# A change to a kernel

A Trainium2 kernel in Tile for eight cores. Each change is traced through the code before it is run; then its result is given, and at the end why.

## The inputs

From the reference program:

~~~python
D_MODEL = 2048
BATCH = 1
SEQ = 256
DEPTH = 1
D_MIX = D_MODEL
D_FOX = D_MIX // 2
D_HGRN = D_MIX - D_FOX
FOX_HEADS = 8
FOX_HEAD_DIM = D_FOX // FOX_HEADS
HGRN_EXPAND = 128
HGRN_HEADS = D_HGRN // HGRN_EXPAND
HGRN_DV = D_HGRN // HGRN_HEADS
D_FF = 5632
CONV_WIDTH = 3
PLE_DIM = 256
Q_BLOCK = 128
CHUNK = 64
EPS = 1e-6
OFF_FOX_K = D_FOX
OFF_FOX_V = 2 * D_FOX
OFF_FOX_F = 3 * D_FOX
OFF_HG_Q = OFF_FOX_F + FOX_HEADS
OFF_HG_F = OFF_HG_Q + D_HGRN
OFF_HG_I = OFF_HG_F + D_HGRN
OFF_HG_G = OFF_HG_I + D_HGRN
N_IN = OFF_HG_G + D_HGRN
kernel_name = 'fox_hgrn2_parallel_hybrid_block'
_drawn_inputs = setup_float32
def setup_float32(seed: int = 0) -> dict:
    key = jax.random.key(0)
    ks = jax.random.split(key, 20)
    f32 = jnp.float32
    def nrm(k, shape, fan_in):
        return jax.random.normal(k, shape, f32) * fan_in ** -0.5
    def gain(k, shape):
        return 1.0 + 0.01 * jax.random.normal(k, shape, f32)
    return {
        'x': jax.random.normal(ks[0], (BATCH, SEQ, D_MODEL), f32),
        'p': jax.random.normal(ks[1], (DEPTH, BATCH, SEQ, PLE_DIM), f32),
        'g_mix_pre': gain(ks[2], (DEPTH, D_MODEL)),
        'w_in': nrm(ks[3], (DEPTH, D_MODEL, N_IN), D_MODEL),
        'b_fox_f': jax.random.uniform(ks[4], (DEPTH, FOX_HEADS), f32, minval=1.0, maxval=4.0),
        'w_hgrn_lb': 0.1 * jax.random.normal(ks[5], (DEPTH, D_HGRN), f32),
        'g_hgrn_out': gain(ks[6], (DEPTH, HGRN_DV)),
        'w_out': nrm(ks[7], (DEPTH, D_MIX, D_MODEL), D_MIX),
        'g_mix_post': gain(ks[8], (DEPTH, D_MODEL)),
        'g_ffn_pre': gain(ks[9], (DEPTH, D_MODEL)),
        'w_up': nrm(ks[10], (DEPTH, D_MODEL, 2 * D_FF), D_MODEL),
        'conv_w': nrm(ks[11], (DEPTH, CONV_WIDTH, 2 * D_FF), CONV_WIDTH),
        'conv_b': 0.01 * jax.random.normal(ks[12], (DEPTH, 2 * D_FF), f32),
        'w_down': nrm(ks[13], (DEPTH, D_FF, D_MODEL), D_FF),
        'g_ffn_post': gain(ks[14], (DEPTH, D_MODEL)),
        'g_ple_in': gain(ks[15], (DEPTH, D_MODEL)),
        'w_ple_gate': nrm(ks[16], (DEPTH, D_MODEL, D_MODEL), D_MODEL),
        'w_ple_proj': nrm(ks[17], (DEPTH, PLE_DIM, D_MODEL), PLE_DIM),
        'g_ple_post': gain(ks[18], (DEPTH, D_MODEL)),
    }
def setup_float32(seed=0):
    import zlib
    import numpy as np
    out = dict(_drawn_inputs(seed))
    spreads = {}
    factors = {'g_mix_pre': 3.495,
     'g_hgrn_out': 34.377,
     'g_mix_post': 35.768,
     'g_ffn_pre': 40.4,
     'conv_b': 41.867,
     'g_ffn_post': 184.293,
     'g_ple_in': 175.018,
     'g_ple_post': 200.0}
    for name, (base, spread) in spreads.items():
        noise = np.random.default_rng([zlib.crc32(name.encode()), seed]).standard_normal(out[name].shape)
        drawn = base * np.exp(spread * noise) if base else spread * noise
        out[name] = __import__('jax').numpy.asarray(drawn.astype(out[name].dtype))
    for name, factor in factors.items():
        out[name] = (out[name] * factor).astype(out[name].dtype)
    return out
def setup_inputs():
    return {k: jnp.asarray(v).astype(jnp.bfloat16) for k, v in setup_float32(0).items()}
~~~

## The kernel

This version passes the check below.

~~~python
import numpy as np
import concourse.bass as bass
from concourse import mybir
from concourse.libnrt import PhysicalAddress, get_dma_mask_from_physical, logical_to_physical_core_id
ACTF = mybir.ActivationFunctionType
ALU = mybir.AluOpType
AX = mybir.AxisListType
BF = mybir.dt.bfloat16
HF = mybir.dt.float16
F32 = mybir.dt.float32
EPS = 1e-6
D = 2048
G8 = [list(range(8))]
HS = (64, 32, 16, 8, 4, 2, 1)
def input_shard_spec():
    a = ("core_a", "core_b", "hbm")
    return {
        "x": (None, None, "hbm"),
        "w_in": (None, "hbm", None),
        "g_mix_pre": (None, "hbm"),
        "w_out": (None, None, a),
        "w_down": (None, a, None),
        "w_ple_gate": (None, None, a),
        "w_ple_proj": (None, None, a),
        "g_mix_post": (None, a),
        "g_ffn_pre": (None, a),
        "g_ffn_post": (None, a),
        "g_ple_in": (None, a),
        "g_ple_post": (None, a),
    }
def _constants():
    t = np.arange(128)
    s = t[:, None]
    cols = [s > t]
    for h in HS:
        mid = t - t % (2 * h) + h - 1
        lower = (t % (2 * h)) < h
        cols.append(np.where(lower, (s > t) & (s <= mid), (s > mid) & (s <= t)))
    cols.append(s <= t)
    s32, t32 = np.arange(128)[:, None] % 32, np.arange(32)[None, :]
    for h in HS[2:]:
        same = (s32 // (2 * h)) == (t32 // (2 * h))
        cols.append(same & (s32 % (2 * h) < h) & (t32 % (2 * h) >= h))
    cols.append(s32 == t32)
    cols.append(np.where(s < t, -1e30, 0.0))
    return np.concatenate(cols, axis=1).astype(mybir.dt.np(BF))
def kernel(tc, ins, outs):
    nc = tc.nc
    pid = nc.sync.partition_id()
    E = mybir.EngineType
    with (
        tc.sbuf_pool(name="sb", bufs=1) as sb,
        tc.sbuf_pool(name="wk", bufs=2) as wk,
        tc.psum_pool(name="ps", bufs=1) as pp,
        tc.manual_schedule(engines={E.PE, E.Activation, E.DVE, E.Pool, E.SP}),
    ):
        _body(tc, nc, ins, outs, pid, sb, wk, pp)
def _body(tc, nc, ins, outs, pid, sb, wk, pp):
    act, vec, pool, pe, sp = nc.scalar, nc.vector, nc.gpsimd, nc.tensor, nc.sync
    share = {"fs00": "Yh0", "fs01": "Yf0", "fs10": "Yh1", "fs11": "Yf1", "fr00": "w_k", "fr01": "w_hg",
             "fr10": "w_v", "fr11": "x", "HP00": "w_hf", "HP01": "w_if", "HP10": "w_hq", "HP11": "w_q", "OT0": "EK", "OT1": "EQ", "HG": "EB",  "w_mx": "hT",
             "w_g": "w_o", "aT0": "prod", "uc0": "cst", "cb0": "snd0", "cb1": "snd1", "cb2": "snd2",
             "mg_m0": "r_hf", "mg_m1": "r_hq", "h_m0": "gg", "h_m1": "ge", "mg_f0": "r_k", "mg_f1": "r_hg",
             "h_f0": "r_v", "h_f1": "r_if", "t_z0": "gs", "t_z1": "ro", "u_z0": "r_q", "u_z1": "rB", "z0": "zt", "z1": "ab",
             "r2B0": "qT", "r2B1": "kT", "xs": "diag", "hs0": "lf", "hs1": "kk", "di": "ja0", "t_q": "t_hq", "t_k": "t_hq", "t_hg": "t_hq"}
    def S(name, shape, dt=BF):
        return sb.tile(shape, dt, name=name, tag=share.get(name, name))
    def W(name, shape, dt=BF):
        return wk.tile(shape, dt, name=name)
    def P(bank, name, shape, dt=F32):
        return pp.tile(shape, dt, name=name, tag=f"b{bank}")
    def mm(out, lhsT, rhs, start, stop):
        return pe.matmul(out, lhsT, rhs, start=start, stop=stop, skip_group_check=True)
    def after(inst, other):
        tc.add_manual_dep(inst.ins, other.ins.name,
                          mybir.DependencyInfo(mybir.DependencyClass.Sync, mybir.DependencyReason.DATA),
                          reason="placed by hand")
    epst = S("epst", [128, 1], F32)
    vec.memset(epst[:], EPS)
    def rsqrt(out, ssum, n):
        act.activation(out, ssum, ACTF.Ln, scale=1.0 / n, bias=epst[:])
        act.activation(out, out, ACTF.Exp, scale=-0.5)
    pair = pid // 2
    x = S("x", [128, 2, 1024])
    xsrc = ins["x"][0].rearrange("(a p) f -> p a f", p=128)
    for a in range(2):
        act.dma_start(out=x[:, a, :], in_=xsrc[:, a, :])
    act.preload_act_table_set("natural_log_exp_and_others")
    gv = S("gv", [13, 128])
    sp.dma_start(out=gv[0:8, :], in_=ins["g_mix_pre"][0].rearrange("(k f) -> k f", f=128))
    const = nc.inline_tensor(_constants(), name="mix_consts")
    cst = S("cst", list(const.shape))
    c_seg = cst[:, 0:1024]
    c_pre = cst[:, 1024:1152]
    c_msk = cst[:, 1152:1344]
    c_cau = cst[:, 1344:1472]
    win = ins["w_in"][0].rearrange("(kt p) n -> p kt n", p=128)
    def load_in(name, off, gate=None, n=256):
        t = S(name, [128, 8, n])
        d = sp.dma_start(out=t[:, :, 0:256], in_=win[:, :, bass.ds(pair * 256 + off, 256)])
        if gate is not None:
            after(d, gate)
        return t
    w_hf = load_in("w_hf", 4104)
    w_hq = load_in("w_hq", 3080)
    mine = {e: e.partition_id() % 2 for e in (act, vec)}
    other = {e: (e.partition_id() + 1) % 2 for e in (act, vec)}
    ident = S("ident", [128, 128])
    pool.memset(ident[:], 1.0)
    pool.affine_select(ident[:], ident[:], pattern=[[1, 128]], base=0, channel_multiplier=-1,
                       compare_op=ALU.is_equal, fill=0.0)
    identf = S("identf", [128, 128], F32)
    pool.tensor_copy(identf[:], ident[:])
    identh = S("identh", [128, 128], HF)
    pool.tensor_copy(identh[:], ident[:])
    onec = S("onec", [128, 256])
    pool.memset(onec[:], 1.0)
    c_one = onec[:, 0:128]
    onef = S("onef", [128, 128], F32)
    pool.memset(onef[:], 1.0)
    def warm(bank, n):
        pw = P(bank, "pwarm", [128, 256])
        for _ in range(n):
            mm(pw[:], c_one, onec[:], True, True)
    AT = S("AT", [128, 2, 128], HF)
    pool.memset(AT[:], 0.0)
    Yh = [S(f"Yh{b}", [128, 8, 128], HF) for b in range(2)]
    Yf = [S(f"Yf{b}", [128, 8, 128], HF) for b in range(2)]
    STm = [S(f"STm{b}", [128, 8, 3], F32) for b in range(2)]
    H = [[S(f"H{b}{m}", [128, 8, 128], HF) for m in range(2)] for b in range(2)]
    fs = [[S(f"fs{b}{p}", [128, 8, 128]) for p in range(2)] for b in range(2)]
    def gather(cc, sem, dst, src):
        send(cc, sem, dst, src)()
    def send(cc, sem, dst, src):
        inc = cc.remote_dma_broadcast_einops(dst, src, remote_sem=sem, repeat="R p f -> S p R f")
        return lambda: cc.wait_inc(sem, inc, acquire=[dst])
    names = ("ss", "hf", "hq", "if", "q", "k", "hg", "v")
    xc = S("xc", [128, 2, 2, 256])
    width = {"ss": 2, "if": 258}
    recv = {n: S("r_" + n, [128, width.get(n, 256)], F32) for n in names}
    flat = [t[:] for t in Yh + Yf] + [STm[0][:], STm[1][:], H[0][0][:], H[1][0][:]] + [recv[n][:] for n in names] + [xc[:, 1], H[0][1][:], H[1][1][:]]
    with tc.collective(replica_groups=G8, shared_outs=flat, sems=len(flat)) as cc:
        def sendbuf(n):
            w = width.get(n, 256)
            return sb.tile([128, w], F32, name="s_" + n, tag=f"snd{names.index(n) % 3}")
        def swap(n, src):
            sem = cc.sems[8 + names.index(n)]
            for arm in tc.SwitchCoreId([mybir.EngineType.Pool], n=128):
                dst = logical_to_physical_core_id(arm.logical ^ 1, arm.node_id_4, trn_type="TRN2")
                pa = PhysicalAddress.from_phys(dst)
                cc.remote_dma(recv[n][:], src[:], remote_sem=sem, pid=pa.pnc, routing_id=pa.rid,
                              dma_engine_mask=get_dma_mask_from_physical(arm.pa.phys, dst))
            cc.wait_inc(sem, 16, acquire=[recv[n][:]])
        def swap_x(sem):
            for arm in tc.SwitchCoreId([mybir.EngineType.Pool], n=128):
                rank = arm.logical % 8
                dst = logical_to_physical_core_id(arm.logical ^ 1, arm.node_id_4, trn_type="TRN2")
                pa = PhysicalAddress.from_phys(dst)
                c = 256 * ((rank ^ 1) % 4)
                for h in range(2):
                    cc.remote_dma(xc[:, 1, h], x[:, h, c : c + 256], remote_sem=sem, pid=pa.pnc, routing_id=pa.rid,
                                  dma_engine_mask=get_dma_mask_from_physical(arm.pa.phys, dst))
            cc.wait_inc(sem, 32, acquire=[xc[:, 1]])
        ss = S("ss", [128, 2, 2], F32)
        s0 = S("s0", [128, 2], F32)
        rx = S("rx", [128, 2], F32)
        warm(5, 9)
        pg = P(6, "pg", [128, 8], BF)
        pe.transpose(pg[:], gv[0:8, :], ident[0:8, 0:8])
        gT = S("gT", [128, 8], F32)
        hT_ = S("hT", [128, 8, 256], HF)
        hT = [hT_[:, k, :] for k in range(8)]
        ptx = [P(g, f"ptx{g}", [128, 4, 128], BF) for g in range(4)]
        def evac(g):
            a, k0 = g // 2, 4 * (g % 2)
            o = hT_[:, k0 : k0 + 4, 128 * a : 128 * a + 128]
            if g != 1:
                vec.tensor_tensor(o, ptx[g][:], gT[:, k0 : k0 + 4].unsqueeze(2).to_broadcast([128, 4, 128]), ALU.mult)
            else:
                for k in range(4):
                    act.activation(o[:, k, :], ptx[g][:, k, :], ACTF.Copy, scale=gT[:, k0 + k : k0 + k + 1])
        for a in range(2):
            for kt in range(8):
                pe.transpose(ptx[2 * a + kt // 4][:, kt % 4, :], x[:, a, 128 * kt : 128 * kt + 128], ident[:])
        def square(a):
            ja = S(f"ja{a}", [128, 512])
            jv = S(f"jv{a}", [128, 512])
            act.activation(ja[:], x[:, a, 0:512], ACTF.Square, accum_out=ss[:, a, 0:1])
            return vec.scalar_tensor_tensor(jv[:], x[:, a, 512:1024], 1.0, x[:, a, 512:1024], ALU.mult, ALU.mult,
                                            accum_out=ss[:, a, 1:2])
        sq = square(0)
        vec.tensor_copy(gT[:], pg[:])
        evac(0)
        evac(1)
        evac(2)
        evac(3)
        square(1)
        sso = sendbuf("ss")
        vec.tensor_tensor(sso[:], ss[:, :, 0], ss[:, :, 1], ALU.add)
        swap("ss", sso)
        w_if = load_in("w_if", 5128, sq, 258)
        def tokmajor(bank, name, w, hook=None):
            ps = P(bank, name, [128, 2, 256])
            for b in range(2):
                if b and hook:
                    hook()
                for kt in range(8):
                    m = mm(ps[:, b, :], hT[kt][:, 128 * b : 128 * b + 128], w[:, kt, 0:256], b == 0 and kt == 0, kt == 7)
            return ps, m
        def featmajor(bank, name, w):
            ps = P(bank, name, [128, 2, 256])
            for h in range(2):
                for kt in range(8):
                    m = mm(ps[:, h, :], w[:, kt, 128 * h : 128 * h + 128], hT[kt], h == 0 and kt == 0, kt == 7)
            return ps, m
        def tok(ps, e, which, b=None):
            c = bass.ds(which[e] * 128, 128)
            return ps[:, :, c] if b is None else ps[:, b, c]
        def send_feat(n, ps):
            o = sendbuf(n)
            act.copy(o[:].unsqueeze(1), ps[:, bass.ds(other[act], 1), :])
            swap(n, o)
        def sum_feat(n, ps):
            t = S(f"t_{n}", [128, 256], F32)
            vec.tensor_tensor(t[:].unsqueeze(1), ps[:, bass.ds(mine[vec], 1), :], recv[n][:].unsqueeze(1), ALU.add)
            return t
        pz, m_hf = tokmajor(4, "pz_hf", w_hf)
        d = sp.dma_start(out=w_if[:, :, 256:258], in_=win[:, :, bass.ds(pair * 2 + 3072, 2)])
        after(d, m_hf)
        for i, n in enumerate(("g_ffn_pre", "g_ple_in")):
            d = sp.dma_start(out=gv[8 + 2 * i : 10 + 2 * i, :], in_=ins[n][0].rearrange("(k f) -> k f", f=128))
            after(d, m_hf)
        d = sp.dma_start(out=gv[12:13, :], in_=ins["g_hgrn_out"][0:1, :])
        after(d, m_hf)
        bfox = S("bfox", [128, 1])
        d = sp.dma_start(out=bfox[:], in_=ins["b_fox_f"][0:1, bass.ds(pid, 1)].to_broadcast([128, 1]))
        after(d, m_hf)
        d = sp.dma_start(out=cst[:], in_=const[:, :])
        after(d, m_hf)
        w_q = load_in("w_q", 0, m_hf)
        s_hf = sendbuf("hf")
        act.copy(s_hf[:].rearrange("p (b c) -> p b c", b=2), tok(pz, act, other))
        swap("hf", s_hf)
        vec.tensor_tensor(s0[:], sso[:], recv["ss"][:], ALU.add)
        rsqrt(rx[:], s0[:], D)
        diag = S("diag", [128, 2, 128], F32)
        for a in range(2):
            vec.tensor_scalar(diag[:, a, :], ident[:], rx[:, a : a + 1], None, ALU.mult)
        ps_hq, m_hq = featmajor(7, "ps_hq", w_hq)
        send_feat("hq", ps_hq)
        prB = P(6, "prB", [128, 2, 128])
        for a in range(2):
            m_rb = mm(prB[:, a, :], onef[:], diag[:, a, :], True, True)
        w_hg = load_in("w_hg", 6152, m_rb)
        rB = S("rB", [128, 256], F32)
        zt = S("zt", [128, 2, 128], F32)
        ab = S("ab", [128, 2, 128], F32)
        zm = S("zm", [128, 2, 128], F32)
        lf = S("lf", [128, 2, 128], HF)
        kk = S("kk", [128, 2, 128], HF)
        vec.tensor_tensor(zt[:], tok(pz, vec, mine), recv["hf"][:].rearrange("p (b c) -> p b c", b=2), ALU.add)
        for b in range(2):
            vec.tensor_scalar(zt[:, b], zt[:, b], rx[:, b : b + 1], None, ALU.mult)
        act.activation(ab[:], zt[:], ACTF.Abs)
        act.activation(ab[:], ab[:], ACTF.Exp, scale=-1.0)
        act.activation(ab[:], ab[:], ACTF.Ln, bias=1.0)
        vec.tensor_scalar(zm[:], zt[:], 0.0, -1.0, ALU.max, ALU.mult)
        vec.tensor_copy(rB[:], prB[:].rearrange("p a t -> p (a t)"))
        pz_if, _ = tokmajor(5, "pz_if", w_if)
        pf = P(0, "pf", [128, 2, 2])
        for b in range(2):
            for kt in range(8):
                m_if = mm(pf[:, b, :], hT[kt][:, 128 * b : 128 * b + 128], w_if[:, kt, 256:258], b == 0 and kt == 0, kt == 7)
        w_k = load_in("w_k", 1024, m_if)
        s_if = sendbuf("if")
        vec.scalar_tensor_tensor(lf[:], zt[:], 0.0, ab[:], ALU.min, ALU.subtract)
        vec.tensor_tensor(zm[:], zm[:], ab[:], ALU.subtract)
        zf = S("zf", [128, 2, 1], F32)
        vec.tensor_copy(s_if[:, 256:258].unsqueeze(2), pf[:, :, bass.ds(other[vec], 1)])
        vec.tensor_copy(zf[:], pf[:, :, bass.ds(mine[vec], 1)])
        act.activation(kk[:], zm[:], ACTF.Exp)
        qT = S("qT", [128, 2, 128], HF)
        t_hq = sum_feat("hq", ps_hq)
        vec.tensor_tensor(qT[:].rearrange("p b t -> p (b t)"), t_hq[:], rB[:], ALU.mult)
        s_i = s_if[:, 0:256].rearrange("p (b c) -> p b c", b=2)
        for b in range(2):
            act.activation(s_i[:, b], tok(pz_if, act, other, b), ACTF.Copy, scale=rx[:, b : b + 1])
        swap("if", s_if)
        EB = S("EB", [128, 2, 8, 128], HF)
        for b in range(2):
            for c in range(2):
                pD = P(2 * b + c, f"pD{b}{c}", [128, 512])
                if b == 1 and c == 0:
                    mm(pD[:, 0:128], lf[:, b, :], c_pre, True, True)
                    mm(pD[:, 128:512], lf[:, b, :], c_seg[:, 128:512], True, True)
                else:
                    mm(pD[:], lf[:, b, :], c_seg[:, 512 * c : 512 * c + 512], True, True)
                act.activation(EB[:, b, 4 * c : 4 * c + 4, :].rearrange("p l t -> p (l t)"), pD[:], ACTF.Exp)
        pkT = P(4, "pkT", [128, 2, 128], HF)
        for b in range(2):
            pe.transpose(pkT[:, b, :], kk[:, b, :], identh[:])
        kT = S("kT", [128, 2, 128], HF)
        vec.tensor_copy(kT[:], pkT[:])
        ps_q, m_q = featmajor(6, "ps_q", w_q)
        w_v = load_in("w_v", 2048, m_q)
        send_feat("q", ps_q)
        EK = S("EK", [128, 2, 8, 128], HF)
        EQ = S("EQ", [128, 2, 8, 128], HF)
        def products(e, b, c, which=(0, 1)):
            for dst, src, skip in [((EK, kT, 1), (EQ, qT, 0))[i] for i in which]:
                l0 = 1 if c == 0 and b == skip else 4 * c
                l1 = 4 * c + 4
                e.tensor_tensor(dst[:, b, l0:l1, :], EB[:, b, l0:l1, :],
                                src[:, b, :].unsqueeze(1).to_broadcast([128, l1 - l0, 128]), ALU.mult)
        ps_hg, m_hg = featmajor(4, "ps_hg", w_hg)
        send_feat("hg", ps_hg)
        products(vec, 0, 0)
        products(vec, 0, 1)
        fa = S("fa", [128, 2], F32)
        lff = S("lff", [128, 2], HF)
        zf_ = zf[:, :, 0]
        bfx = S("bfx", [128, 1], F32)
        vec.tensor_copy(bfx[:], bfox[:])
        vec.tensor_tensor(zf_, zf_, recv["if"][:, 256:258], ALU.add)
        for b in range(2):
            vec.tensor_scalar(zf[:, b, :], zf[:, b, :], rx[:, b : b + 1], bfx[:], ALU.mult, ALU.add)
        act.activation(fa[:], zf_, ACTF.Abs)
        act.activation(fa[:], fa[:], ACTF.Exp, scale=-1.0)
        act.activation(fa[:], fa[:], ACTF.Ln, bias=1.0)
        products(vec, 1, 0)
        products(vec, 1, 1)
        ps_k, m_k = featmajor(7, "ps_k", w_k)
        w_o = S("w_o", [128, 16, 256])
        osrc = ins["w_out"][0].rearrange("(kt p) n -> p kt n", p=128)
        d = sp.dma_start(out=xc[:, 0], in_=xsrc[:, :, bass.ds((pid % 4) * 256, 256)])
        after(d, m_hg)
        def load_o(gate, q):
            d = sp.dma_start(out=w_o[:, 8 * q : 8 * q + 8, :], in_=osrc[:, 8 * q : 8 * q + 8, :])
            after(d, gate)
        load_o(m_hg, 0)
        load_o(m_k, 1)
        send_feat("k", ps_k)
        t_q = sum_feat("q", ps_q)
        fq = S("fq", [128, 256], HF)
        vec.scalar_tensor_tensor(fq[:], t_q[:], float(128 ** -0.5), rB[:], ALU.mult, ALU.mult)
        vec.tensor_scalar(zf_, zf_, 0.0, -1.0, ALU.min, ALU.mult)
        vec.tensor_tensor(lff[:], zf_, fa[:], ALU.add)
        iv = S("iv", [128, 2, 128], HF)
        r_i = recv["if"][:, 0:256].rearrange("p (b c) -> p b c", b=2)
        for b in range(2):
            vec.scalar_tensor_tensor(iv[:, b], tok(pz_if, vec, mine, b), rx[:, b : b + 1], r_i[:, b], ALU.mult, ALU.add)
        t_hg = sum_feat("hg", ps_hg)
        gg = S("gg", [128, 256], F32)
        ge = S("ge", [128, 256], F32)
        vec.tensor_tensor(gg[:], t_hg[:], rB[:], ALU.mult)
        fk = S("fk", [128, 256], HF)
        pAd = P(1, "pAd", [128, 2, 6, 32])
        for b in range(2):
            for g in range(4):
                sl = slice(32 * g, 32 * g + 32)
                mm(pAd[sl, b, 5, :], kT[:, b, sl], qT[:, b, sl], True, True)
                for l in range(5):
                    mm(pAd[sl, b, l, :], EK[:, b, 3 + l, sl], EQ[:, b, 3 + l, sl], True, True)
        pA = P(0, "pA", [128, 3, 128])
        for b in range(2):
            mm(pA[0:64, 1 + b, 64:128], EK[:, b, 1, 0:64], EQ[:, b, 1, 64:128], True, True)
            mm(pA[0:32, 1 + b, 32:64], EK[:, b, 2, 0:32], EQ[:, b, 2, 32:64], True, True)
            mm(pA[64:96, 1 + b, 96:128], EK[:, b, 2, 64:96], EQ[:, b, 2, 96:128], True, True)
        m_sc = mm(pA[:, 0, :], EK[:, 0, 0, :], EQ[:, 1, 0, :], True, True)
        prod = S("prod", [128, 2, 192], F32)
        red = S("red", [128, 2, 32], F32)
        vec.tensor_tensor(prod[:], pAd[:].rearrange("p b l t -> p b (l t)"),
                          c_msk.unsqueeze(1).to_broadcast([128, 2, 192]), ALU.mult)
        t_k = sum_feat("k", ps_k)
        vec.tensor_tensor(fk[:], t_k[:], rB[:], ALU.mult)
        vec.tensor_reduce(red[:], prod[:].rearrange("p b (l t) -> p b t l", l=6), AX.X, ALU.add)
        A01 = S("A01", [128, 128], HF)
        act.copy(AT[0:64, :, 64:128], pA[0:64, 1:3, 64:128])
        act.copy(AT[0:32, :, 32:64], pA[0:32, 1:3, 32:64])
        act.copy(AT[64:96, :, 96:128], pA[64:96, 1:3, 96:128])
        act.copy(A01[:], pA[:, 0, :])
        act.activation(ge[:], gg[:], ACTF.Abs)
        act.activation(ge[:], ge[:], ACTF.Exp, scale=-1.0)
        act.activation(ge[:], ge[:], ACTF.Ln, bias=1.0)
        pS = P(3, "pS", [128, 384])
        bc = lambda b: lff[:, b : b + 1].to_broadcast([128, 128])
        mm(pS[:, 0:128], bc(0), c_pre, True, False)
        mm(pS[:, 128:256], bc(0), c_pre, False, False)
        mm(pS[:, 256:384], bc(0), c_one, False, False)
        mm(pS[:, 256:384], bc(1), c_pre, False, False)
        mm(pS[:, 0:128], ident[:], c_cau, False, False)
        m_s = mm(pS[:, 256:384], ident[:], c_cau, False, False)
        nmx = S("nmx", [128, 2], F32)
        sm = S("sm", [128, 2], F32)
        Pr = S("Pr", [128, 384], HF)
        rng = (slice(0, 128), slice(128, 384))
        pO = P(0, "pO", [128, 2, 128])
        pg2 = P(6, "pg2", [128, 13], BF)
        pe.transpose(pg2[:], gv[:], ident[0:13, 0:13])
        gT2 = S("gT2", [128, 5], F32)
        def hook():
            mm(pS[:, 0:128], fq[:, 0:128], fk[:, 0:128], False, True)
            mm(pS[:, 128:384], fq[:, 128:256], fk[:], False, True)
        pz_v, m_v = tokmajor(2, "pz_v", w_v, hook)
        for b in range(2):
            vec.tensor_reduce(nmx[:, b : b + 1], pS[:, rng[b]], AX.X, ALU.max, negate=True)
        for g in range(4):
            sl = slice(32 * g, 32 * g + 32)
            vec.tensor_copy(AT[sl, :, 32 * g : 32 * g + 32], red[sl, :, :])
        s_v = sendbuf("v")
        r_v = recv["v"][:].rearrange("p (b c) -> p b c", b=2)
        for b in range(2):
            act.activation(Pr[:, rng[b]], pS[:, rng[b]], ACTF.Exp, bias=nmx[:, b : b + 1], accum_out=sm[:, b : b + 1])
            if b == 0:
                act.copy(s_v[:].rearrange("p (b c) -> p b c", b=2), tok(pz_v, act, other))
        swap("v", s_v)
        swap_x(cc.sems[16])
        mm(pO[:, 0, :], iv[:, 0, :], AT[:, 0, :], True, True)
        mm(pO[:, 1, :], iv[:, 0, :], A01[:], False, False)
        mm(pO[:, 1, :], iv[:, 1, :], AT[:, 1, :], False, True)
        vec.tensor_copy(gT2[:], pg2[:, 8:13])
        vec.scalar_tensor_tensor(ge[:], gg[:], 0.0, ge[:], ALU.min, ALU.subtract)
        osq = S("osq", [128, 256])
        pO_ = pO[:].rearrange("p b t -> p (b t)")
        gs = S("gs", [128, 256], F32)
        vec.scalar_tensor_tensor(gs[:], gg[:], gT2[:, 4:5], pO_, ALU.mult, ALU.mult)
        act.activation(osq[:], pO_, ACTF.Square)
        pR = P(1, "pR", [128, 256])
        mm(pR[:], c_one, osq[:], True, True)
        ro = S("ro", [128, 256], F32)
        act.activation(ro[:], pR[:], ACTF.Ln, scale=1.0 / 128, bias=epst[:])
        vec.reciprocal(sm[:], sm[:])
        for b in range(2):
            vec.tensor_scalar(Pr[:, rng[b]], Pr[:, rng[b]], sm[:, b : b + 1], None, ALU.mult)
        pPT = P(5, "pPT", [128, 3, 128], HF)
        for j in range(3):
            pe.transpose(pPT[:, j, :], Pr[:, 128 * j : 128 * j + 128], identh[:])
        vs = S("vs", [128, 2, 128], F32)
        vv = S("vv", [128, 2, 128], HF)
        vec.tensor_tensor(vs[:], tok(pz_v, vec, mine), r_v, ALU.add)
        PT = S("PT", [128, 3, 128], HF)
        act.copy(PT[:], pPT[:])
        vec.scalar_tensor_tensor(ro[:], ro[:], -0.5, ge[:], ALU.mult, ALU.add)
        for b in range(2):
            vec.tensor_scalar(vv[:, b], vs[:, b], rx[:, b : b + 1], None, ALU.mult)
        act.activation(ro[:], ro[:], ACTF.Exp)
        warm(3, 8)
        pY = P(6, "pY", [128, 2, 128])
        mm(pY[:, 0, :], vv[:, 0, :], PT[:, 0, :], True, True)
        mm(pY[:, 1, :], vv[:, 0, :], PT[:, 1, :], False, False)
        mm(pY[:, 1, :], vv[:, 1, :], PT[:, 2, :], False, True)
        yhg = S("yhg", [128, 256], HF)
        yfx = S("yfx", [128, 256], HF)
        y_hg = vec.tensor_tensor(yhg[:], gs[:], ro[:], ALU.mult)
        y_done = act.copy(yfx[:], pY[:].rearrange("p b t -> p (b t)"))
        for b in range(2):
            gather(cc, cc.sems[b], Yh[b][:], yhg[:, 128 * b : 128 * b + 128])
            gather(cc, cc.sems[2 + b], Yf[b][:], yfx[:, 128 * b : 128 * b + 128])
        warm(3, 14)
        xo = S("xo", [128, 2, 256])
        vpid = vec.partition_id()
        from_partner = (vpid % 2 + vpid // 4) % 2
        vec.tensor_copy(xo[:].unsqueeze(1), xc[:, bass.ds(from_partner, 1)])
        sc = S("sc", [128, 2], F32)
        sci = S("sci", [128, 2], F32)
        lsc = S("lsc", [128, 2], F32)
        xs = S("xs", [128, 2, 256], HF)
        di = S("di", [128, 2, 128], F32)
        vec.tensor_scalar(sc[:], rx[:], 16.0, None, ALU.min)
        act.activation(lsc[:], sc[:], ACTF.Ln)
        vec.reciprocal(sci[:], sc[:])
        for b in range(2):
            vec.tensor_scalar(xs[:, b, :], xo[:, b, :], sc[:, b : b + 1], None, ALU.mult)
            vec.tensor_scalar(di[:, b, :], ident[:], sci[:, b : b + 1], None, ALU.mult)
        def load(gate, out, in_):
            d = sp.dma_start(out=out, in_=in_)
            after(d, gate)
        w_u = S("w_u", [128, 16, 2, 704])
        usrc = ins["w_up"][0].rearrange("(kt p) n -> p kt n", p=128)
        def load_u(gate, c0, c1, q0, q1, n):
            for q in range(q0, q1):
                k, half = n * (q // 2), q % 2
                load(gate, w_u[:, k : k + n, half, c0:c1], usrc[:, k : k + n, bass.ds(pid * 704 + 5632 * half + c0, c1 - c0)])
        gp = {n: S(n, [128, 256]) for n in ("g_mix_post", "g_ffn_post", "g_ple_post")}
        load(m_hg, gp["g_mix_post"][:], ins["g_mix_post"][0:1, :].to_broadcast([128, 256]))
        cwr = S("cwr", [8, 704])
        pt = S("pt", [128, 2, 256])
        w_pr = S("w_pr", [128, 2, 256])
        for half in range(2):
            cols = bass.ds(pid * 704 + 5632 * half, 704)
            load(m_k, cwr[3 * half : 3 * half + 3, :], ins["conv_w"][0][:, cols])
            load(m_k, cwr[6 + half : 7 + half, :], ins["conv_b"][0:1, cols])
        load(m_k, pt[:], ins["p"][0, 0].rearrange("(a p) f -> p a f", p=128))
        load(m_k, w_pr[:], ins["w_ple_proj"][0].rearrange("(k p) n -> p k n", p=128))
        load_u(m_v, 0, 256, 0, 3, 4)
        load_u(y_done, 0, 256, 3, 5, 4)
        def stats(b, name, src, gpost, res):
            st = S(f"st_{name}{b}", [128, 3], F32)
            mg = S(f"mg_{name}{b}", [128, 256], F32)
            j1, j2, j3 = (W(f"j{i}", [128, 256]) for i in range(3))
            vec.tensor_tensor(mg[:], src, gpost, ALU.mult)
            act.activation(j1[:], src, ACTF.Square, accum_out=st[:, 0:1])
            vec.scalar_tensor_tensor(j2[:], mg[:], 2.0, res, ALU.mult, ALU.mult, accum_out=st[:, 1:2])
            m = act.activation(j3[:], mg[:], ACTF.Square, accum_out=st[:, 2:3])
            return st, mg, m
        def post_rstd(b, name, ST):
            rd = S(f"rd_{name}{b}", [128, 3], F32)
            r = S(f"r_{name}{b}", [128, 2], F32)
            vec.tensor_reduce(rd[:], ST[:].rearrange("p r f -> p f r"), AX.X, ALU.add)
            rsqrt(r[:, 0:1], rd[:, 0:1], D)
            return rd, r
        def pre_rstd(b, name, rd, r, ssq):
            q = S(f"q_{name}{b}", [128, 1], F32)
            vec.scalar_tensor_tensor(q[:], rd[:, 2:3], r[:, 0:1], rd[:, 1:2], ALU.mult, ALU.add)
            vec.scalar_tensor_tensor(q[:], q[:], r[:, 0:1], ssq, ALU.mult, ALU.add)
            rsqrt(r[:, 1:2], q[:], D)
            return q
        def residual(b, name, mg, r, res, dt=F32):
            h = S(f"h_{name}{b}", [128, 256], dt)
            vec.scalar_tensor_tensor(h[:], mg[:], r[:, 0:1], res, ALU.mult, ALU.add)
            return h
        def featurize(b, name, t, gpre, bank, dt, idn):
            pT = P(bank, f"pT_{name}{b}", [128, 2, 128], dt)
            o = S(f"o_{name}{b}", [128, 2, 128], dt)
            for m in range(2):
                pe.transpose(pT[:, m, :], t[:, 128 * m : 128 * m + 128], idn[:])
            d = vec.tensor_tensor(o[:], pT[:], gpre.unsqueeze(2).to_broadcast([128, 2, 128]), ALU.mult)
            return o, d, pT
        def project(b):
            pM = P(5 + b, f"pM{b}", [128, 256])
            for half, Y in ((1, Yh[b]), (0, Yf[b])):
                for k in range(8):
                    mm(pM[:], Y[:, k, :], w_o[:, 8 * half + k, :],
                       half == 1 and k == 0, half == 0 and k == 7)
            return pM
        def first(b):
            rd = S(f"rd_m{b}", [128, 3], F32)
            r = S(f"r_m{b}", [128, 3], F32)
            vec.tensor_reduce(rd[:], STm[b][:].rearrange("p r f -> p f r"), AX.X, ALU.add)
            act.activation(r[:, 0:1], rd[:, 0:1], ACTF.Ln, scale=1.0 / D, bias=epst[:])
            act.activation(r[:, 2:3], r[:, 0:1], ACTF.Exp, scale=-0.5, bias=lsc[:, b : b + 1])
            act.activation(r[:, 0:1], r[:, 0:1], ACTF.Exp, scale=-0.5)
            return rd, r
        hs = [S(f"hs{b}", [128, 256], HF) for b in range(2)]
        def turn_send(b, banks):
            o = S(f"o_m{b}", [128, 2, 128], HF)
            pTs, ds, waits = [], [], []
            for m in range(2):
                pT = P(banks[m], f"pT_m{b}{m}", [128, 128], HF)
                pe.transpose(pT[:], hs[b][:, 128 * m : 128 * m + 128], identh[:])
                pTs.append(pT)
            for m in range(2):
                ds.append(vec.tensor_scalar(o[:, m, :], pTs[m][:], gT2[:, m : m + 1], None, ALU.mult))
                waits.append(send(cc, cc.sems[(6 + b, 17 + b)[m]], H[b][m][:], o[:, m, :]))
            return pTs, ds, waits
        r2B = [S(f"r2B{b}", [128, 128], F32) for b in range(2)]
        def rows(b, bank):
            pr = P(bank, f"pr{b}", [128, 128])
            mm(pr[:], onef[:], di[:, b, :], True, True)
            vec.tensor_copy(r2B[b][:], pr[:])
        w_mx = S("w_mx", [128, 16, 128])
        ubank = ((0, 1, 2), (3, 4, 7))
        NS = (4, 4, 3)
        pU = [None, None]
        def up_banks(b):
            pU[b] = [P(ubank[b][i], f"pU{b}{i}", [128, 4, 128]) for i in range(3)]
        def up_mm(b, slot, kt):
            w = w_mx[:, kt, :] if slot == 10 else w_u[:, kt, slot % 2, 128 * (slot // 2) : 128 * (slot // 2) + 128]
            mm(pU[b][slot // 4][:, slot % 4, :], w, H[b][kt % 2][:, kt // 2, :],
               kt == 0 and slot % 4 == 0, kt == 15)
        def up(b, slots, k0, k1, kms=(0, 1)):
            for kt in (k for m in kms for k in range(k0 + m, k1, 2)):
                for slot in slots:
                    up_mm(b, slot, kt)
        og = S("og", [128, 2, 128], HF)
        h1, q1 = [None] * 2, [None] * 2
        pM0 = project(0)
        st0 = S("st_m0", [128, 3], F32)
        mg0 = S("mg_m0", [128, 256], F32)
        vec.tensor_tensor(mg0[:], pM0[:], gp["g_mix_post"][:], ALU.mult)
        j1, j2, j3 = (W(f"j{i}", [128, 256]) for i in range(3))
        act.activation(j1[:], pM0[:], ACTF.Square, accum_out=st0[:, 0:1])
        m0 = vec.scalar_tensor_tensor(j2[:], mg0[:], 2.0, xo[:, 0, :], ALU.mult, ALU.mult, accum_out=st0[:, 1:2])
        act.activation(j3[:], mg0[:], ACTF.Square, accum_out=st0[:, 2:3])
        gather(cc, cc.sems[4], STm[0][:], st0[:])
        load_u(m0, 0, 256, 5, 8, 4)
        pM1 = project(1)
        st1 = S("st_m1", [128, 3], F32)
        mg1 = S("mg_m1", [128, 256], F32)
        j1, j2, j3 = (W(f"j{i}", [128, 256]) for i in range(3))
        rd0, r0 = first(0)
        vec.tensor_tensor(mg1[:], pM1[:], gp["g_mix_post"][:], ALU.mult)
        vec.scalar_tensor_tensor(hs[0][:], mg0[:], r0[:, 2:3], xs[:, 0, :], ALU.mult, ALU.add)
        act.activation(j1[:], pM1[:], ACTF.Square, accum_out=st1[:, 0:1])
        vec.scalar_tensor_tensor(j2[:], mg1[:], 2.0, xo[:, 1, :], ALU.mult, ALU.mult, accum_out=st1[:, 1:2])
        act.activation(j3[:], mg1[:], ACTF.Square, accum_out=st1[:, 2:3])
        pcw = P(3, "pcw", [128, 6, 8], BF)
        for j in range(5):
            pe.transpose(pcw[:, j, :], cwr[:, 128 * j : 128 * j + 128], ident[0:8, 0:8])
        pe.transpose(pcw[0:64, 5, :], cwr[:, 640:704], ident[0:8, 0:8])
        pe.transpose(pcw[64:128, 5, :], cwr[:, 640:704], ident[0:8, 0:8])
        ppT = P(4, "ppT", [128, 2, 256], BF)
        for k in range(2):
            for a in range(2):
                pe.transpose(ppT[:, k, 128 * a : 128 * a + 128], pt[:, a, 128 * k : 128 * k + 128], ident[:])
        warm(1, 4)
        wait_st1 = send(cc, cc.sems[5], STm[1][:], st1[:])
        _, ds0, waits = turn_send(0, (5, 6))
        wait_st1()
        for w in waits:
            w()
        load_u(ds0[1], 256, 704, 0, 3, 2)
        pT = S("pT", [128, 2, 256])
        vec.tensor_copy(pT[:], ppT[:])
        q1[0] = pre_rstd(0, "m", rd0, r0, s0[:, 0:1])
        rd1, r1 = first(1)
        vec.tensor_scalar(di[:, 0, :], di[:, 0, :], r0[:, 1:2], None, ALU.mult)
        pE = P(7, "pE", [128, 2, 256])
        warm(1, 4)
        for b in range(2):
            for k in range(2):
                mm(pE[:, b, :], pT[:, k, 128 * b : 128 * b + 128], w_pr[:, k, :], b == 0 and k == 0, b == 1 and k == 1)
        warm(1, 1)
        vec.scalar_tensor_tensor(hs[1][:], mg1[:], r1[:, 2:3], xs[:, 1, :], ALU.mult, ALU.add)
        up_banks(0)
        up(0, range(4), 0, 16, (0,))
        rows(0, 5)
        pTm1, ds1, waits = turn_send(1, (5, 6))
        d1 = ds1[1]
        for w in waits:
            w()
        load_u(d1, 256, 704, 3, 16, 2)
        up(0, range(4), 0, 8, (1,))
        cw = S("cw", [128, 11, 4], F32)
        cwp = cw[:, 0:10, :].rearrange("p (j two) f -> p two j f", two=2)
        for half in range(2):
            vec.tensor_copy(cwp[:, half, :, 0:3], pcw[:, 0:5, 3 * half : 3 * half + 3])
            vec.tensor_copy(cwp[:, half, :, 3:4], pcw[:, 0:5, 6 + half : 7 + half])
            sl = slice(64 * half, 64 * half + 64)
            vec.tensor_copy(cw[sl, 10, 0:3], pcw[sl, 5, 3 * half : 3 * half + 3])
            vec.tensor_copy(cw[sl, 10, 3:4], pcw[sl, 5, 6 + half : 7 + half])
        cwh = S("cwh", [128, 11, 1], HF)
        vec.tensor_copy(cwh[:], cw[:, :, 1:2])
        q1[1] = pre_rstd(1, "m", rd1, r1, s0[:, 1:2])
        for m in range(2):
            vec.tensor_scalar(og[:, m, :], pTm1[m][:], gT2[:, 2 + m : 3 + m], None, ALU.mult)
        up(0, range(4), 8, 16, (1,))
        vec.tensor_scalar(di[:, 1, :], di[:, 1, :], r1[:, 1:2], None, ALU.mult)
        rows(1, 6)
        h1[0] = residual(0, "m", mg0, r0, xo[:, 0, :])
        h1[1] = residual(1, "m", mg1, r1, xo[:, 1, :])
        up_banks(1)
        up(1, range(4), 0, 16)
        eh = S("eh", [128, 2, 256], F32)
        act.copy(eh[:], pE[:])
        w_d = S("w_d", [128, 6, D])
        dsrc = ins["w_down"][0]
        for j in range(6):
            n = 64 if j == 5 else 128
            for e in range(128 // n):
                load(d1, w_d[n * e : n * e + n, j, :], dsrc[128 * j : 128 * j + n, :])
        w_g = S("w_g", [128, 16, 256])
        gsrc = ins["w_ple_gate"][0].rearrange("(kt p) n -> p kt n", p=128)
        for q in range(2):
            load(d1, w_g[:, 8 * q : 8 * q + 8, :], gsrc[:, 8 * q : 8 * q + 8, :])
        for n in ("g_ffn_post", "g_ple_post"):
            load(d1, gp[n][:], ins[n][0:1, :].to_broadcast([128, 256]))
    fr = [[S(f"fr{b}{p}", [128, 8, 128]) for p in range(2)] for b in range(2)]
    STf = [S(f"STf{b}", [128, 8, 6], F32) for b in range(2)]
    HP = [[S(f"HP{b}{m}", [128, 8, 128]) for m in range(2)] for b in range(2)]
    STz = [S(f"STz{b}", [128, 8, 1], F32) for b in range(2)]
    OT = [S(f"OT{b}", [128, 8, 256]) for b in range(2)]
    HG = S("HG", [128, 8, 256], HF)
    flat = [t[:] for u in (fr[0], fr[1], STf, HP[0], HP[1], STz, OT, [HG]) for t in u]
    with tc.collective(replica_groups=G8, shared_outs=flat, sems=17) as cc:
        hal = S("hal", [128, 11, 2], F32)
        hc = S("hc", [128, 11, 2], F32)
        hm = S("hm", [128, 11], F32)
        aT = [S(f"aT{b}", [128, 6, 128]) for b in range(2)]
        cbs, sgs = {}, {}
        def conv_head(b, i, then=None):
            n = NS[i]
            lo = 4 * i
            uc = S(f"uc{len(cbs) % 2}", [128, 4, 128], HF)
            cb = S(f"cb{len(cbs) % 3}", [128, 4, 128], HF)
            c1 = S("c1", [128, 4, 128], HF)
            c0 = S("c0", [128, 4, 128], HF)
            cbs[b, i] = cb
            vec.tensor_tensor(uc[:, 0:n, :], pU[b][i][:, 0:n, :], r2B[b][:].unsqueeze(1).to_broadcast([128, n, 128]), ALU.mult)
            if then:
                then()
            if b == 0:
                sl = slice(lo, lo + n)
                pool.tensor_copy(hal[:, sl, :], uc[:, 0:n, 126:128])
                pool.tensor_tensor(hc[:, sl, 0], hal[:, sl, 1], cw[:, sl, 1], ALU.mult)
                pool.tensor_tensor(hm[:, sl], hal[:, sl, 0], cw[:, sl, 0], ALU.mult)
                pool.tensor_tensor(hc[:, sl, 0], hc[:, sl, 0], hm[:, sl], ALU.add)
                pool.tensor_tensor(hc[:, sl, 1], hal[:, sl, 1], cw[:, sl, 0], ALU.mult)
            for s in range(n):
                w = cw[:, lo + s, :]
                if s % 2:
                    act.activation(cb[:, s, :], uc[:, s, :], ACTF.Identity, scale=w[:, 2:3], bias=w[:, 3:4])
                else:
                    vec.tensor_scalar(cb[:, s, :], uc[:, s, :], w[:, 2:3], w[:, 3:4], ALU.mult, ALU.add)
                if s % 2:
                    act.activation(c0[:, s, :], uc[:, s, :], ACTF.Copy, scale=w[:, 0:1])
                else:
                    vec.tensor_scalar(c0[:, s, :], uc[:, s, :], w[:, 0:1], None, ALU.mult)
            vec.tensor_tensor(c1[:, 0:n, :], uc[:, 0:n, :], cwh[:, lo : lo + n, :].to_broadcast([128, n, 128]), ALU.mult)
            vec.tensor_tensor(cb[:, 0:n, 1:128], cb[:, 0:n, 1:128], c1[:, 0:n, 0:127], ALU.add)
            vec.tensor_tensor(cb[:, 0:n, 2:128], cb[:, 0:n, 2:128], c0[:, 0:n, 0:126], ALU.add)
            if b == 1:
                vec.tensor_tensor(cb[:, 0:n, 0:2], cb[:, 0:n, 0:2], hc[:, lo : lo + n, :], ALU.add)
        def conv_silu(b, i):
            sg = W("sg", [128, 2, 128], HF)
            sgs[b, i] = sg
            act.activation(sg[:], cbs[b, i][:, 0 : 3 : 2, :], ACTF.Silu)
        def conv_mul(b, i):
            cb, sg = cbs[b, i], sgs[b, i]
            if i == 2:
                um = W("um", [64, 128], HF)
                vec.tensor_copy(um[:], cb[64:128, 2, :])
                vec.tensor_tensor(aT[b][:, 4, :], sg[:, 0, :], cb[:, 1, :], ALU.mult)
                vec.tensor_tensor(aT[b][0:64, 5, :], sg[0:64, 1, :], um[:], ALU.mult)
                vec.tensor_copy(aT[b][64:128, 5, :], aT[b][0:64, 5, :])
            else:
                vec.tensor_tensor(aT[b][:, 2 * i : 2 * i + 2, :], sg[:], cb[:, 1:4:2, :], ALU.mult)
        act.preload_act_table_set("silu_and_others")
        conv_head(0, 0)
        conv_silu(0, 0)
        for q in range(8):
            for half in range(2):
                pool.tensor_copy(w_mx[:, 2 * q : 2 * q + 2, 64 * half : 64 * half + 64],
                                 w_u[:, 2 * q : 2 * q + 2, half, 640:704])
        conv_head(1, 0, lambda: conv_mul(0, 0))
        conv_silu(1, 0)
        up(0, range(4, 10), 0, 8)
        up(0, range(4, 8), 8, 16)
        up(0, range(8, 10), 8, 16)
        up(0, (10,), 0, 16)
        conv_head(0, 1, lambda: conv_mul(1, 0))
        conv_silu(0, 1)
        conv_head(0, 2, lambda: conv_mul(0, 1))
        conv_silu(0, 2)
        up(1, range(4, 8), 0, 16)
        up(1, range(8, 11), 0, 16)
        dbank = ((0, 1, 2, 5), (3, 4, 7, 6))
        pds = {}
        def w_dc(c):
            return w_d[:].rearrange("p j (r q f) -> p j q r f", r=8, q=4)[:, :, c]
        def down(b, c):
            if c % 2 == 0:
                for e in (0, 1):
                    pds[b, c + e] = P(dbank[b][c + e], f"pd{b}{c + e}", [128, 8, 64])
                    sl = slice(64 * e, 64 * e + 64)
                    mm(pds[b, c + e][:].rearrange("p r f -> p (r f)"), aT[b][sl, 5, :], w_dc(c + e)[sl, 5], True, False)
            pd = pds[b, c]
            for j in range(5):
                mm(pd[:].rearrange("p r f -> p (r f)"), aT[b][:, j, :], w_dc(c)[:, j], False, j == 4)
            return pd
        def evacuate(b, c, pd, e):
            c2 = 64 * (c % 2)
            (act.copy if e is act else vec.tensor_copy)(
                fs[b][c // 2][:, :, c2 : c2 + 64], pd[:])
            if c % 2:
                p = c // 2
                sem = cc.sems[2 * b + p]
                inc = cc.remote_dma_broadcast_einops(fr[b][p][:], fs[b][p][:], remote_sem=sem,
                                                     rearrange="R P S F -> S P R F")
                cc.wait_inc(sem, inc, acquire=[fr[b][p][:]])
        mgf = [S(f"mg_f{b}", [128, 256], F32) for b in range(2)]
        stf = [S(f"st_f{b}", [128, 6], F32) for b in range(2)]
        of = [S(f"o_f{b}", [128, 2, 128]) for b in range(2)]
        def piece(b, m, bank):
            pF = P(bank, f"pF{b}{m}", [128, 128])
            for r in range(8):
                mm(pF[:], ident[:], fr[b][m][:, r, :], r == 0, r == 7)
            return pF
        def piece_stats(b, m, pF):
            cols = slice(128 * m, 128 * m + 128)
            j1, j2, j3 = (W(f"j{i}", [128, 256]) for i in range(3))
            mg, st = mgf[b][:, cols], stf[b]
            vec.tensor_tensor(mg, pF[:], gp["g_ffn_post"][:, cols], ALU.mult)
            act.activation(j1[:, 0:128], pF[:], ACTF.Square, accum_out=st[:, 3 * m : 3 * m + 1])
            vec.scalar_tensor_tensor(j2[:, 0:128], mg, 2.0, h1[b][:, cols], ALU.mult, ALU.mult,
                                     accum_out=st[:, 3 * m + 1 : 3 * m + 2])
            act.activation(j3[:, 0:128], mg, ACTF.Square, accum_out=st[:, 3 * m + 2 : 3 * m + 3])
        def stats_send(b):
            gather(cc, cc.sems[4 + b], STf[b][:], stf[b][:])
        def first_rstd(b):
            rd = S(f"rd_f{b}", [128, 3], F32)
            r = S(f"r_f{b}", [128, 2], F32)
            vec.tensor_reduce(rd[:], STf[b][:].rearrange("p r (q f) -> p f (r q)", f=3), AX.X, ALU.add)
            rsqrt(r[:, 0:1], rd[:, 0:1], D)
            return rd, r
        def piece_turn(b, m, t, bank, dt, idn):
            pT = P(bank, f"pT_f{b}{m}", [128, 128], dt)
            pe.transpose(pT[:], t[:, 128 * m : 128 * m + 128], idn[:])
            return pT
        def piece_send(b, m, pT):
            vec.tensor_scalar(of[b][:, m, :], pT[:], gT2[:, 2 + m : 3 + m], None, ALU.mult)
            gather(cc, cc.sems[((6, 16), (7, 13))[b][m]], HP[b][m][:], of[b][:, m, :])
        def piece_mm(pG, b, m, k0=0, k1=8):
            for k in range(k0, k1):
                mm(pG[:], HP[b][m][:, k, :], w_g[:, 2 * k + m, :], m == 0 and k == 0, m == 1 and k == 7)
        def ple_mm(pG, X, k0=0, k1=16):
            for kt in range(k0, k1):
                mm(pG[:], X[:, kt // 2, 128 * (kt % 2) : 128 * (kt % 2) + 128], w_g[:, kt, :], kt == 0, kt == 15)
        def gated(b, t):
            z = S(f"z{b}", [128, 256], F32)
            jz = W("j0", [128, 256])
            st = S(f"st_z{b}", [128, 1], F32)
            vec.tensor_tensor(z[:], t[:], eh[:, b, :], ALU.mult)
            vec.scalar_tensor_tensor(jz[:], z[:], 1.0, z[:], ALU.mult, ALU.mult, accum_out=st[:])
            gather(cc, cc.sems[8 + b], STz[b][:], st[:])
            return z
        def gain(z):
            vec.tensor_tensor(z[:], z[:], gp["g_ple_post"][:], ALU.mult)
        def final_rstd(b):
            rd = S(f"rd_z{b}", [128, 1], F32)
            r = S(f"r_z{b}", [128, 1], F32)
            vec.tensor_reduce(rd[:], STz[b][:].rearrange("p r f -> p f r"), AX.X, ALU.add)
            rsqrt(r[:], rd[:], D)
            return r
        def finish(b, z, r, h2):
            ot = S(f"ot{b}", [128, 256])
            vec.scalar_tensor_tensor(ot[:], z[:], r, h2[:], ALU.mult, ALU.add)
            n = 64 if b else 128
            for t in range(128 // n):
                sl = slice(n * t, n * t + n)
                gather(cc, cc.sems[10 + 4 * t * b + b], OT[b][sl], ot[sl])
                sp.dma_start(out=outs[0][0][128 * b + n * t : 128 * b + n * t + n, :],
                             in_=OT[b][sl].rearrange("p k f -> p (k f)"))
        gather(cc, cc.sems[12], HG[:], og[:].rearrange("p m t -> p (m t)"))
        conv_head(1, 1, lambda: conv_mul(0, 2))
        conv_silu(1, 1)
        pdA = [down(0, c) for c in range(4)]
        conv_head(1, 2, lambda: conv_mul(1, 1))
        evacuate(0, 0, pdA[0], act)
        conv_silu(1, 2)
        conv_mul(1, 2)
        evacuate(0, 1, pdA[1], act)
        evacuate(0, 2, pdA[2], vec)
        evacuate(0, 3, pdA[3], act)
        act.preload_act_table_set("natural_log_exp_and_others")
        pdB = [down(1, 0)]
        pF = [piece(0, m, (0, 1)[m]) for m in range(2)]
        evacuate(1, 0, pdB[0], act)
        for m in range(2):
            piece_stats(0, m, pF[m])
        stats_send(0)
        pdB += [down(1, 1)]
        evacuate(1, 1, pdB[1], act)
        pdB += [down(1, 2)]
        rdA, rA = first_rstd(0)
        hbA = residual(0, "fb", mgf[0], rA, h1[0][:], BF)
        pT = [piece_turn(0, m, hbA, (2, 5)[m], BF, ident) for m in range(2)]
        for m in range(2):
            piece_send(0, m, pT[m])
        pre_rstd(0, "f", rdA, rA, q1[0][:])
        h2A = residual(0, "f", mgf[0], rA, h1[0][:])
        evacuate(1, 2, pdB[2], vec)
        pdB += [down(1, 3)]
        evacuate(1, 3, pdB[3], act)
        act.preload_act_table_set("sigmoid_and_others")
        pGA = P(7, "pG0", [128, 256])
        pF1a = piece(1, 0, 3)
        piece_stats(1, 0, pF1a)
        piece_mm(pGA, 0, 0, 0, 4)
        pTa = piece_turn(1, 0, mgf[1], 4, F32, identf)
        piece_send(1, 0, pTa)
        piece_mm(pGA, 0, 0, 4, 8)
        piece_mm(pGA, 0, 1, 0, 3)
        pF1b = piece(1, 1, 0)
        piece_mm(pGA, 0, 1, 3, 8)
        mg, j4 = mgf[1][:, 128:256], W("j2", [128, 256])
        vec.tensor_tensor(mg, pF1b[:], gp["g_ffn_post"][:, 128:256], ALU.mult)
        j1 = W("j1", [128, 256])
        act.activation(j1[:, 0:128], pF1b[:], ACTF.Square, accum_out=stf[1][:, 3:4])
        tA = S("t_z0", [128, 256], F32)
        act.activation(tA[:], pGA[:], ACTF.Sigmoid, scale=rA[:, 1:2])
        act.preload_act_table_set("natural_log_exp_and_others")
        pTb = piece_turn(1, 1, mgf[1], 2, F32, identf)
        for i, (c, f) in enumerate(((h1[1][:, 128:256], 2.0), (mg, 1.0))):
            vec.scalar_tensor_tensor(j4[:, 0:128], mg, f, c, ALU.mult, ALU.mult, accum_out=stf[1][:, 4 + i : 5 + i])
        stats_send(1)
        piece_send(1, 1, pTb)
        zA = gated(0, tA)
        pGh = P(5, "pGh", [128, 256])
        ple_mm(pGh, HG)
        pGB = P(6, "pG1", [128, 256])
        piece_mm(pGB, 1, 0)
        piece_mm(pGB, 1, 1)
        rdB, rB_ = first_rstd(1)
        qr = S("qr", [128, 2], F32)
        rr = S("rr", [128, 2], F32)
        vec.tensor_reduce(qr[:, 1:2], STz[0][:].rearrange("p r f -> p f r"), AX.X, ALU.add)
        vec.scalar_tensor_tensor(qr[:, 0:1], rdB[:, 2:3], rB_[:, 0:1], rdB[:, 1:2], ALU.mult, ALU.add)
        vec.scalar_tensor_tensor(qr[:, 0:1], qr[:, 0:1], rB_[:, 0:1], q1[1][:], ALU.mult, ALU.add)
        rsqrt(rr[:], qr[:], D)
        gain(zA)
        act.preload_act_table_set("sigmoid_and_others")
        Gh = S("Gh", [128, 256], F32)
        vec.tensor_scalar(Gh[:], pGh[:], sci[:, 1:2], None, ALU.mult)
        finish(0, zA, rr[:, 1:2], h2A)
        h2B = residual(1, "f", mgf[1], rB_, h1[1][:])
        tB = S("t_z1", [128, 256], F32)
        vec.scalar_tensor_tensor(tB[:], pGB[:], rB_[:, 0:1], Gh[:], ALU.mult, ALU.add)
        act.activation(tB[:], tB[:], ACTF.Sigmoid, scale=rr[:, 0:1])
        act.preload_act_table_set("natural_log_exp_and_others")
        zB = gated(1, tB)
        gain(zB)
        finish(1, zB, final_rstd(1)[:], h2B)
~~~

## The check

Each version is built for the chip and then run in the instruction-level simulator with its race detector on. The run must end, and the outputs must be finite and agree with the reference within bounds. A version can fail by a data race, a semaphore race, a deadlock, NaN or inf, wrong values, a read of memory that it has not written, or a refusal by the build. The simulator fills memory that was never written with NaN and refuses most reads of bytes that still belong to an earlier tile. Tile gives a tile its slot at its first write; tiles of one tag take their slots in the order in which the code first writes them, while other ready work may be reordered; a deadlock over slots is found when the kernel is built.

## Change 1, to the kernel above

~~~diff
--- before.py
+++ after.py
@@ -612,9 +612,7 @@
         load_u(ds0[1], 256, 704, 0, 3, 2)
         pT = S("pT", [128, 2, 256])
         vec.tensor_copy(pT[:], ppT[:])
-        q1[0] = pre_rstd(0, "m", rd0, r0, s0[:, 0:1])
         rd1, r1 = first(1)
-        vec.tensor_scalar(di[:, 0, :], di[:, 0, :], r0[:, 1:2], None, ALU.mult)
         pE = P(7, "pE", [128, 2, 256])
         warm(1, 4)
         for b in range(2):
@@ -622,15 +620,18 @@
                 mm(pE[:, b, :], pT[:, k, 128 * b : 128 * b + 128], w_pr[:, k, :], b == 0 and k == 0, b == 1 and k == 1)
         warm(1, 1)
         vec.scalar_tensor_tensor(hs[1][:], mg1[:], r1[:, 2:3], xs[:, 1, :], ALU.mult, ALU.add)
+        q1[0] = pre_rstd(0, "m", rd0, r0, s0[:, 0:1])
+        vec.tensor_scalar(di[:, 0, :], di[:, 0, :], r0[:, 1:2], None, ALU.mult)
         up_banks(0)
-        up(0, range(4), 0, 16, (0,))
-        rows(0, 5)
+        up(0, range(4), 0, 8, (0,))
         pTm1, ds1, waits = turn_send(1, (5, 6))
         d1 = ds1[1]
         for w in waits:
             w()
         load_u(d1, 256, 704, 3, 16, 2)
+        up(0, range(4), 8, 16, (0,))
         up(0, range(4), 0, 8, (1,))
+        rows(0, 4)
         cw = S("cw", [128, 11, 4], F32)
         cwp = cw[:, 0:10, :].rearrange("p (j two) f -> p two j f", two=2)
         for half in range(2):
@@ -646,7 +647,7 @@
             vec.tensor_scalar(og[:, m, :], pTm1[m][:], gT2[:, 2 + m : 3 + m], None, ALU.mult)
         up(0, range(4), 8, 16, (1,))
         vec.tensor_scalar(di[:, 1, :], di[:, 1, :], r1[:, 1:2], None, ALU.mult)
-        rows(1, 6)
+        rows(1, 5)
         h1[0] = residual(0, "m", mg0, r0, xo[:, 0, :])
         h1[1] = residual(1, "m", mg1, r1, xo[:, 1, :])
         up_banks(1)
~~~

### Trace

1. The hunks, in order.
 - Hunk 1 takes `q1[0] = pre_rstd(0, ...)` and the in-place scale of `di[:, 0, :]` out from around `first(1)`. Tiles: `q_m0`, `r_m0`, `di`.
 - Hunk 2 puts both back after `hs[1]`. It splits the even-kt `up(0, range(4), 0, 16, (0,))` into 0..8 and 8..16 around `turn_send(1, (5, 6))`. It moves `rows(0, 5)` after the odd 0..8 part, as `rows(0, 4)`.
 - Hunk 3 turns `rows(1, 6)` into `rows(1, 5)`.
 - No shape, semaphore index or SBUF tag alters; PSUM tags b4, b5 and b6 see a new tile order.

2. Moved `pre_rstd(0)`. It reads `rd0`, `r0[:, 0:1]` and `s0[:, 0:1]`, all written before the old place: `rd0, r0 = first(0)` stands before `mg1`. It writes `q_m0` and `r0[:, 1:2]`. Does anything between the two places read those? `first(1)` uses `rd1`, `r1`, `STm[1]` and `lsc`; `hs[1]` uses `r1[:, 2:3]`. Neither does. The only reader of `r0[:, 1:2]` is the `di` scale, which moved along directly behind. `q1[0]` is next read in the second collective.

3. ACT/DVE cycle from the new order? DVE: reduce `rd1`, `hs[1]`, two `q` operations, `di` scale. ACT: three activations of `first(1)`, then Ln and Exp into `r0[:, 1:2]`. `hs[1]` waits on ACT's `r1`, which waits on `rd1`; then Ln waits on `q`, and `di` waits on Exp. Each edge points forward in both queues. `STm[1]` is acquired by `wait_st1()`, which is issued on Pool earlier, and its send needs only `st1`.

4. The kt coverage. `range(k0 + m, k1, 2)` gives 0,2,4,6; then 8,10,12,14; then, with m=1, 1,3,5,7; and from the later call 9,11,13,15. All sixteen appear once. The first matmul is kt=0, slot 0, with `start` true; slots 1..3 at kt=0 find cleared bits in bank 0 and overwrite, while later ones add. kt=15 is still last. The PSUM rule in the Trainium skill, that `first_mm` clears a whole bank, is therefore met once per group: transposes between the halves go to banks 5 and 6, not bank 0.

5. Operand readiness. Even kt reads `H[0][0]`, odd kt `H[0][1]`; both waits are in the `for w in waits` after `turn_send(0, ...)`, ahead of everything here. Slots 0..3 use `w_u` columns 0..255, loaded through `load_u(..., 0, 256, ...)`; the 256..704 loads do not overlap them.

6. Bank 5 and 6 order in `turn_send(1, (5, 6))`. Bank 5 formerly held `pT_m00`, `pr0`, `pT_m10`; now `pT_m00`, `pT_m10`, `pr1`. The transpose into `pT_m10` waits for DVE's read of `pT_m00` through `ds`, already issued ahead of it. Bank 6: `pT_m01`, `pT_m11`, then `pd13` later. No tile is left waiting for a release that is issued behind it.

7. `rows(0, 4)`. Does bank 4 still hold live data? Its tenant is `ppT`, whose sole reader `vec.tensor_copy(pT[:], ppT[:])` precedes `first(1)`. The next tenant is `pU[1][1]`, and `up_banks(1)` comes later; its first write is `up(1, range(4, 8), 0, 16)` in the second collective. So the order is ppT, pr0, pU11. PE writes `pr0` from `di[:, 0]`, which DVE scaled earlier; DVE copies it to `r2B[0]` before the `cw` copies.

8. Could DVE's wait for `pr0` close a cycle? PE must pass `pT_m1*` (needs `hs[1]`), even 8..14 and odd 1..7, none needing DVE work behind the `r2B` copy. Pool's sends of `o_m1` need `ds1`, ahead of that copy. Peers depend on nothing later either.

9. `rows(1, 5)`. Readers of `pT_m10` are the `ds1` scale and the `og` operation for m=0; both are on DVE before `di[:, 1, :]` is scaled, which the matmul needs anyway. `pT_m11` in bank 6 is read by `ds1[1]` and `og` m=1. Bank 5's next tile, `pd03`, follows in the second collective, after `r2B[1]` is copied; bank 6's is later still.

10. `r2B[0]` shares the `qT` tag, whose readers finished in the mixer. Its first use is `conv_head(0, 0)`, after the new write. Gates `ds0[1]` and `d1` are still defined before their loads.

11. Weighing: the riskiest new access is `pr0` in bank 4, between `ppT` and `pU[1][1]`; the earlier `pT` copy and the later `up(1, range(4, 8), ...)` close it. Arithmetic is unchanged apart from timing. A pass is forecast.

Verdict before the run: it passes the check (chance of passing: 95 in 100).

### Result

The version passed the check.

## Why change 1 passed

A near version deadlocked:

~~~text
concourse.bass_interp.DeadlockException: Deadlock detected!
Tile pr0_2185 (needed by I-2186, InstMatmult from kernel.py::73) is waiting for a slot of tag 'b5' of pool 'ps' (bufs=1); all of that tag's slots are held by pT_m10_2130.
If the tiles on a line above must be live at the same time, raise bufs= for their tag or give some of them another tag.
Core 0, ins I-2187, InstTensorCopy from kernel.py::560 deadlocked waiting for instruction I-2186, InstMatmult from kernel.py::73 to complete in instruction I-2187
Core 0, ins I-2189, InstTensorCopy from kernel.py::638 deadlocked waiting for instruction I-2187, InstTensorCopy from kernel.py::560 to start in instruction I-2189
[cut]
~~~

From that version to this one:

~~~diff
--- before.py
+++ after.py
@@ -632,5 +632,5 @@
         up(0, range(4), 8, 16, (0,))
         up(0, range(4), 0, 8, (1,))
-        rows(0, 5)
+        rows(0, 4)
         cw = S("cw", [128, 11, 4], F32)
         cwp = cw[:, 0:10, :].rearrange("p (j two) f -> p two j f", two=2)
~~~

The tightest place is the slot that `rows(0, ...)` takes after `turn_send(1, (5, 6))`. The tile `pT_m10` sits in bank 5 and has two DVE readers: the `ds` scale inside `turn_send`, and `og` through `vec.tensor_scalar(og[:, m, :], pTm1[m][:], ...)`. The second stands behind the `r2B[0]` copy and the `cw` copies.

The near version wrote `rows(0, 5)`. There `pr0` needs the one slot of `b5`, held by `pT_m10` until `og` has read it. `og` stands behind the copy `vec.tensor_copy(r2B[b][:], pr[:])` on DVE, and that copy needs `pr0`. The message shows this: `pr0_2185` waits for `b5`, held by `pT_m10_2130`; I-2187, likely that copy, waits for I-2186, and I-2189 waits for I-2187. The `og` link is read from the code; the message is cut.

`rows(0, 4)` keeps it right. Bank 4 held `ppT`, whose only reader, `vec.tensor_copy(pT[:], ppT[:])`, is issued before `first(1)`; its next tenant, `pU11`, is first written in the second collective. `rows(1, 5)` may use bank 5 because it follows both `og` operations.

The deciding rule: with one slot per tag (`bufs=1` in the code) and the order on each engine fixed by `manual_schedule`, a new tile waits until the last access to the tile that holds the slot; the message names the holder.

The trace in hindsight. The forecast was right. Step 7 decided it: `ppT` is finished with bank 4 before `pr0`, and `pU[1][1]` comes later. Step 8 asks the question that the near version fails, whether DVE's wait for `pr0` closes a cycle, and step 9 names `og` as the second reader of `pT_m10`. The trace does not say that bank 5 would have failed at the earlier place. One detail of step 3 is false: `wait_st1()` is not issued on Pool, since this `cc.wait_inc`, without `block_collective=True`, executes nothing and holds no engine. The later accesses to `STm[1]` wait for the count, here the `rd1` reduce in `first(1)` on DVE. The step's conclusion stands, because the send of `st1` is still issued ahead and needs only `st1`. The pass settles in the simulator the doubts about the engine cycle, the split `up` order and the moved `rows`; it shows nothing about the chip. No step rested on left-out lines.

To carry over. When a write to a single-slot PSUM tag is moved in a hand-ordered kernel, list every reader of the tag's current tile, the late ones included, and check that none stands behind an instruction that waits for the new tile.
